# A change to a kernel

A Trainium2 kernel in raw Bass. Each change is traced through the code before it is run; then its result is given, and at the end why.

## The inputs

From the reference program:

~~~python
D_MODEL = 1024
BATCH = 1
SEQ = 256
DEPTH = 2
N_A_LAYERS = DEPTH // 2
N_B_LAYERS = DEPTH - N_A_LAYERS
LRU_WIDTH = D_MODEL
LRU_HEADS = 8
LRU_BLOCK = LRU_WIDTH // LRU_HEADS
CONV_WIDTH = 4
LRU_C = 8.0
ATTN_HEADS = 16
ATTN_HEAD_DIM = 64
ATTN_WIDTH = ATTN_HEADS * ATTN_HEAD_DIM
Q_BLOCK = 128
PEER_HEADS = 8
PEER_NKEYS = 128
PEER_EXPERTS = PEER_NKEYS * PEER_NKEYS
PEER_TOPK = 16
PEER_QDIM = 256
PEER_HALF = PEER_QDIM // 2
PEER_CHUNK = 128
PLE_DIM = 256
EPS = 1e-6
DEPTH_2 = 1
D_ATTN = D_MODEL // 2
HEAD_DIM_A = 64
N_HEADS_A = D_ATTN // HEAD_DIM_A
DILATED_PAIRS = ((128, 1), (512, 4), (2048, 16))
D_REC = D_MODEL - D_ATTN
HGRN_EXPAND = 128
N_HEADS_R = D_REC // HGRN_EXPAND
HEAD_DIM_R = D_REC // N_HEADS_R
HGRN_CHUNK = 32
D_FORGET = N_HEADS_R * HGRN_EXPAND
D_IN = 3 * D_ATTN + 2 * D_FORGET + 2 * D_REC
N_EXPERTS = 32
TOP_K = 4
D_FF = D_MODEL
SWIGLU_LIMIT = 7.0
SWIGLU_ALPHA = 1.702
MOE_BLOCK = 128
_drawn_inputs = setup_inputs
def setup_inputs(seed=0):
    out = dict(first_inputs(seed))
    for name, value in second_inputs(seed + 1).items():
        if name != "x":
            out[name + "_2"] = value
    return out
def setup_inputs(seed=0):
    import zlib
    import numpy as np
    out = dict(_drawn_inputs(seed))
    spreads = {}
    factors = {'a_b_r': 5.425,
     'a_b_i': 5.209,
     'norm_ffn': 2.799,
     'norm_ple': 4.641,
     'hgrn_lb_2': 3.028,
     'hgrn_norm_w_2': 2.674,
     'g_post_ffn_2': 3.97,
     'b_router_2': 2.669,
     'b_gu_2': 8.0,
     'b_down_2': 8.0}
    for name, (base, spread) in spreads.items():
        noise = np.random.default_rng([zlib.crc32(name.encode()), seed]).standard_normal(out[name].shape)
        drawn = base * np.exp(spread * noise) if base else spread * noise
        out[name] = __import__('jax').numpy.asarray(drawn.astype(out[name].dtype))
    for name, factor in factors.items():
        out[name] = (out[name] * factor).astype(out[name].dtype)
    return out
~~~

## The kernel

This version passes the check below. Parts that the changes do not touch are left out, as marked.

~~~python
from contextlib import ExitStack
import numpy as np
# ... lines 3 to 8 stand in the diff
ACT = mybir.ActivationFunctionType
AX = mybir.AxisListType
P = 128
T = 256
TT = T // P
D = 1024
KC = D // P
EPS = 1e-6
HEADS = 16
PH = 8
NK = 128
TOPK = 16
E2 = 32
# ... lines 22 to 28 stand in the diff
STREAM = (
    ("a_in", 4, "AA"), ("a_gates", 1, "A" * 8), ("a_out", 2, "DD"),
# ... lines 31 to 35 left out
    ("ada", 12, "DD"), ("mix_in", 7, ("AA", "AA", "AA", "DD", "AA", "AA", "DD")), ("mix_out", 2, "DD"),
    ("moe", 6, ("D", "D", "D", "DAAA", "A", "A")),
# ... lines 38 to 54 stand in the diff
        "ada0", "ada1", "ada2", "ada3", "ada4", "ada5")
# ... lines 56 to 58 left out
def constant_tables():
# ... lines 60 to 75 left out
    iota = np.tile(np.arange(32, dtype=np.float32), (P, 1))
    small = np.concatenate([np.eye(P, dtype=np.float32), np.tile(np.arange(P, dtype=np.float32), (P, 1))], 1)
    late = np.concatenate([mask, tri, one, neg, cnt, rec, reset, iota], 1)
# ... lines 79 to 85 stand in the diff
    with ExitStack() as ctx:
        def sb(name, shape, dt=F32):
            return ctx.enter_context(nc.sbuf_tensor(name, shape, dt))
        def sem(name):
# ... lines 90 to 97 stand in the diff
        vecs = sb("vecs", [P, len(VECS), 8])
        ss = sb("ss", [P, 2])
        ms = sb("ms", [P, 2])
# ... lines 101 to 114 stand in the diff
        cabf = sb("cabf", [P, 2, TOPK])
        tiny = sb("tiny", [P, 16, 8])
# ... lines 117 to 137 stand in the diff
        lru = [region(8448 + 2048 * i, KC, T) for i in range(6)]
        gate_sb = region(2048, TT, D)
# ... lines 140 to 201 left out
        sgm = region(14848, 2, 2, P)
# ... lines 203 to 209 stand in the diff
        x_loaded = sem("x_loaded")
        small_loaded = sem("small_loaded")
        var_ready, std_ready, hs_ready = sem("var_ready"), sem("std_ready"), sem("hs_ready")
        turned, xT_ready = sem("turned"), sem("xT_ready")
        pads_ready, conv_ready, spl_ready = sem("pads_ready"), sem("conv_ready"), sem("spl_ready")
        expl_ready = sem("expl_ready")
        tanh_ready, sqrt_ready, gated_ready = sem("tanh_ready"), sem("sqrt_ready"), sem("gated_ready")
# ... lines 217 to 223 stand in the diff
        o_done, o_taken = sem("o_done"), sem("o_taken")
        cond_sig, cond_ready, diag_ready, row_done, row_taken = (
            sem("cond_sig"), sem("cond_ready"), sem("diag_ready"), sem("row_done"), sem("row_taken"))
        silu_sig, silu_taken = sem("silu_sig"), sem("silu_taken")
        da_done, da_in, da_exp, da_p, da_turned, da_copied, da_o, da_taken = [sem(f"dil_{n}") for n in (
            "scores", "max", "exp", "probs", "turned", "copied", "out", "taken")]
        lb_in, lb_sig, f_ready, logf_ready, b_ready, eb_ready, kd_ready = [sem(f"rec_{n}") for n in (
            "lb_in", "lb_sig", "f", "logf", "b", "exp", "kd")]
        kdt_done, kdt_taken, am_done, am_taken, delta_done, state_ready, ro_done = [sem(f"rec_{n}") for n in (
            "kdt_done", "kdt_taken", "am_done", "am_taken", "delta_done", "state", "out")]
        moe_loaded, logits_done, gexp2_in, gexp2_out, g_ready, gT_done, gT_ready, bd_done, act_ready, sig_ready = [
            sem(f"moe_{n}") for n in ("loaded", "logits", "exp_in", "exp_out", "gates", "gates_turned", "gatesT",
                                      "bias_out", "act", "sigmoid")]
        blocks_ready, first_S, gather0_done, gather0_taken, S_ready, moe_done = [sem(f"moe_{n}") for n in (
            "blocks", "first_onehot", "gather0_done", "gather0_taken", "onehot", "done")]
        member_ready, ranks_done = sem("moe_member"), sem("moe_ranks")
        y_ready, out_stored = sem("y_ready"), sem("out_stored")
        block = ctx.enter_context(nc.Block())
# ... lines 242 to 269 stand in the diff
            load(FIRST["a_gates"], d["a_gates"], words=16 * P)
# ... lines 271 to 279 left out
            n0 = FIRST["moe"]
            w = d["moe"]
            for s in range(RING):
# ... lines 283 to 302 stand in the diff
                    pe.wait_ge(act_took if TILE_ENGINE[m - 3] == "A" else dve_took, TILE_NTH[m - 3])
            def features(stage, s, rhs, free=bank_free, extra=0, n=None):
                n = FIRST[stage] + s if n is None else n
                w = slot_in(n, extra).rearrange("p (k f) -> p k f", k=KC)
                m = ENDS[n] - 2
                for t in range(2):
                    free(m + t)
                    for f in range(2):
                        c = (2 * t + f) * P
                        for k in range(KC):
                            mm = pe.matmul(psum[:, (m + t) % 3, f * T:(f + 1) * T], w[:, k, c:c + P], rhs[:, k, :],
                                           start=(k == 0), stop=(k == KC - 1))
                    mm.then_inc(tile_done, 1)
            def tokens(stage, s, lhs, free=bank_free, extra=0, n=None):
# ... lines 317 to 319 left out
                for t in range(TT):
# ... lines 321 to 324 left out
                    mm.then_inc(tile_done, 1)
            def turn(i, src=hs):
                pe.wait_ge(hs_ready, 2 * (i + 1))
                for b in range(4):
                    for k in range(2):
                        for t in range(TT):
                            c = (2 * b + k) * P
# ... lines 332 to 337 stand in the diff
            for s in range(4):
                features("a_in", s, xT)
# ... lines 340 to 352 left out
            def peer(l, i):
                turn(i)
                pe.wait_ge(xT_ready, 4 * (i + 1) + 4 * l)
# ... lines 356 to 359 left out
                pe.wait_ge(act_took, TILE_NTH[m - 1])
                for g in range(8):
                    bank_free(m + g)
                    for f in range(4):
                        j = 4 * (g % 4) + f
# ... lines 365 to 412 stand in the diff
                for s in range(2):
                    tokens(f"ple_gate{l}", s, xT)
# ... lines 415 to 536 left out
            for c in range(7):
# ... lines 538 to 544 left out
                if c in (2, 6):
                    t = c // 4
                    pe.wait_ge(state_ready, 4 * (c + 1))
                    for a in range(REC_HEADS):
                        o = psum[:, 6 + t, a * P:(a + 1) * P]
                        pe.matmul(o, am[:, a, t, :], vr[:, t, a * P:(a + 1) * P], start=True, stop=False,
                                  skip_group_check=True)
# ... lines 552 to 606 left out
            n0, m0 = FIRST["moe"], tile0("moe")
            n = pe.value_load(blocks[0:1, 0:1], min_val=E2, max_val=2 * E2)
            with pe.Fori(0, n) as i:
                def free(m):
                    j = m - m0
                    if j < 3:
                        pe.wait_ge(act_took, i * 5 + (TILE_NTH[m + 6] - 5))
                    elif TILE_ENGINE[m - 3] == "A":
                        pe.wait_ge(act_took, i * 5 + TILE_NTH[m - 3])
# ... lines 616 to 627 stand in the diff
                        scatter(False)
# ... lines 629 to 632 left out
                mm.then_inc(tile_done, 1)
                free(m0 + 5)
                free(m0 + 6)
                for mm in gather(lambda b: (m0 + 5 + b) % 3):
# ... lines 637 to 647 stand in the diff
            spread(4)
        @block.scalar
        def _(act):
            act.dma_start(small[:], d["small"]).then_inc(small_loaded, 16)
            act.dma_start(vecs[:], d["vecs"]).then_inc(small_loaded, 16)
            def tile_in(m, plus=0):
                act.wait_ge(tile_done, plus + (m + 1))
                return psum[:, m % 3, :]
            def root(i):
                act.wait_ge(var_ready, i + 1)
# ... lines 658 to 663 stand in the diff
            m = tile0("a_in")
            for g in range(4):
                act.activation(gy[:, 2 * g:2 * g + 2, :], two(tile_in(m + g)), ACT.Gelu_apprx_tanh).then_inc(act_took, 1)
            act.wait_ge(pads_ready, 1)
            for g in range(4, 8):
                act.activation(xb[:, 2 * g - 8:2 * g - 6, 3:3 + T], two(tile_in(m + g)), ACT.Copy).then_inc(act_took, 1)
# ... lines 670 to 684 left out
            def peer(l, i):
                root(i)
                m = tile0(f"peer_q{l}")
                for g in range(8):
                    act.activation(qT[:, 2 * g:2 * g + 2, :], two(tile_in(m + g)), ACT.Copy).then_inc(act_took, 1)
                m = tile0(f"peer_keys{l}")
# ... lines 691 to 720 stand in the diff
                m = tile0(f"ple_gate{l}")
                for g in range(4):
                    act.activation(gate_sb[:, g % 2, (g // 2) * 512:(g // 2 + 1) * 512], tile_in(m + g),
                                   ACT.Sigmoid).then_inc(act_took, 1)
# ... lines 725 to 801 left out
            m = tile0("moe")
# ... lines 803 to 818 left out
        def _(dve):
            def tile_in(m, plus=0):
                dve.wait_ge(tile_done, plus + (m + 1))
                return psum[:, m % 3, :]
# ... lines 823 to 838 left out
            def gains(i, gain, gain2=None, shift=None):
                for b in range(4):
# ... lines 841 to 846 left out
                    if shift is None:
                        j.then_inc(xT_ready, 1)
                if gain2 is not None:
                    dve.drain().then_inc(xT_ready, 4)
                if shift is not None:
                    dve.drain()
# ... lines 853 to 858 stand in the diff
            dve.drain()
# ... lines 860 to 925 left out
            def peer(l, i):
# ... lines 927 to 984 stand in the diff
                    dve.tensor_reduce(sums[:, t, :], cval[:, t], AX.X, ALU.add)
# ... lines 986 to 992 left out
                dve.wait_ge(pick_turned, l + 1)
# ... lines 994 to 1007 stand in the diff
                    x = acts[:, :, bass.ds(at, 4)]
# ... lines 1009 to 1015 left out
                for g in range(60, 64):
# ... lines 1017 to 1022 stand in the diff
                        o = h[:, t, c * 512:(c + 1) * 512]
                        dve.tensor_tensor(o, o, psum[:, 4 + 2 * t + c, :], ALU.add)
                dve.drain()
            def ple(l, i):
# ... lines 1027 to 1030 left out
                dve.wait_ge(act_took, TILE_NTH[m - 1])
# ... lines 1032 to 1298 left out
            m = tile0("moe")
# ... lines 1300 to 1333 left out
        def _(pool):
# ... lines 1335 to 1346 left out
def kernel(**inputs):
# ... lines 1348 to 1361 left out
    out["peer_wq"] = np.stack([_columns(w) for w in a["peer_w_q"]])
# ... lines 1363 to 1369 stand in the diff
    out["ple_proj"] = np.ascontiguousarray(
# ... lines 1371 to 1374 left out
    out["bo"] = _columns(a["b_w_o"][0])
# ... lines 1376 to 1385 stand in the diff
    out["br"] = a["b_router_2"]
# ... lines 1387 to 1392 left out
~~~

## The check

Each version is built for the chip and then run in the instruction-level simulator with its race detector on. The run must end, and the outputs must be finite and agree with the reference within bounds. A version can fail by a data race, a semaphore race, a deadlock, NaN or inf, wrong values, a read of memory that it has not written, or a refusal by the build. The simulator fills memory that was never written with NaN and refuses most reads of bytes that still belong to an earlier tile.

## Change 1, to the kernel above

~~~diff
--- before.py
+++ after.py
@@ -3,6 +3,7 @@
 import concourse.bass as bass
 from concourse import mybir
 F32 = mybir.dt.float32
+F32R = mybir.dt.float32r
 U32 = mybir.dt.uint32
 I32 = mybir.dt.int32
 ALU = mybir.AluOpType
@@ -22,7 +23,10 @@
 DIL_HEADS = 8
 REC_HEADS = 4
 CHUNK = 32
-RING = 3
+RING = 2
+UNIT = 512
+UNITS = 8
+PARTS = 3
 SLOT = 4096
 NEG = -3.0e38
 SC = 0.125
@@ -38,17 +42,19 @@
 )
 BLOCK_TILES = 9
 def stream_plan():
-    first, ends, engine, nth = {}, [], [], []
+    first, ends, engine, nth, unit = {}, [], [], [], {}
     count = {"A": 0, "D": 0, "-": 0}
     for stage, slots, who in STREAM:
         first[stage] = len(ends)
+        if stage.startswith(("peer_u", "peer_v")):
+            unit[stage] = UNITS * 32 * len(unit)
         for s in range(slots):
             for e in (who[s] if isinstance(who, tuple) else who):
                 count[e] += 1
                 engine.append(e)
                 nth.append(count[e])
             ends.append(len(engine))
-    return first, ends, engine, nth
+    return first, ends, engine, nth, unit
 VECS = ("norm_mix0", "norm_mix1", "kv_norm", "norm_ffn0", "norm_ffn1", "norm_ple0", "norm_ple1", "final_norm",
         "conv0", "conv1", "conv2", "conv3", "conv_b", "b_r", "b_i", "lam",
         "g_pre_mix", "g_post_mix", "g_pre_ffn", "g_post_ffn", "mix_norm", "c", "lb",
@@ -79,7 +85,8 @@
     assert late.shape[1] == C_END
     return small, late
 def build(nc, d):
-    FIRST, ENDS, TILE_ENGINE, TILE_NTH = stream_plan()
+    FIRST, ENDS, TILE_ENGINE, TILE_NTH, FIRST_UNIT = stream_plan()
+    SPLIT = {FIRST[k] + s: FIRST_UNIT[k] + UNITS * s for k in FIRST_UNIT for s in range(32)}
     def tile0(stage):
         s = FIRST[stage]
         return ENDS[s - 1] if s else 0
@@ -90,8 +97,21 @@
             return ctx.enter_context(nc.semaphore(name))
         ring = sb("ring", [P, RING, SLOT])
         big = sb("big", [P, 32768])
+        def region(at, *shape):
+            n = int(np.prod(shape))
+            v = big[:, at:at + n]
+            if len(shape) == 2:
+                return v.rearrange("p (a b) -> p a b", a=shape[0])
+            if len(shape) == 3:
+                return v.rearrange("p (a b c) -> p a b c", a=shape[0], b=shape[1])
+            return v
         h = sb("h", [P, TT, D])
-        xT = sb("xT", [P, KC, T])
+        xT = region(20480, KC, T)
+        whi = sb("whi", [P, PARTS, UNIT], F32R)
+        wlo = sb("wlo", [P, PARTS, UNIT], F32R)
+        xhi = sb("xhi", [P, KC * T], F32R)
+        xlo = sb("xlo", [P, KC * T], F32R)
+        zero = sb("zero", [P, P])
         small = sb("small", [P, 2 * P])
         ident = small[:, 0:P]
         iota = small[:, P:2 * P]
@@ -101,14 +121,15 @@
         std = sb("std", [P, 2])
         rstd = sb("rstd", [P, 2])
         pick = sb("pick", [P, 3, TT, P])
-        pickT = sb("pickT", [P, 3, T])
+        scratch = sb("scratch", [P, 3 * T])
+        pickT = scratch[:].rearrange("p (a b) -> p a b", a=3)
         cval = sb("cval", [P, TT, PH, TOPK])
         sv = sb("sv", [P, 2, TOPK])
         si = sb("si", [P, 2, TOPK], U32)
         sif = sb("sif", [P, 2, TOPK])
-        keys_in = sb("keys_in", [P, 2, NK])
-        work = sb("work", [P, TOPK, TOPK])
-        cand = sb("cand", [P, TOPK, TOPK])
+        keys_in = scratch[:, 0:T].rearrange("p (a b) -> p a b", a=2)
+        work = scratch[:, T:2 * T].rearrange("p (a b) -> p a b", a=TOPK)
+        cand = scratch[:, 2 * T:3 * T].rearrange("p (a b) -> p a b", a=TOPK)
         cv = sb("cv", [P, TOPK])
         ci = sb("ci", [P, TOPK], U32)
         cab = sb("cab", [P, 2, TOPK], U32)
@@ -117,21 +138,15 @@
         psum = ctx.enter_context(nc.psum_tensor("psum", [P, 8, 512], F32))
         def V8(name):
             return vecs[:, V[name], :]
-        def region(at, *shape):
-            n = int(np.prod(shape))
-            v = big[:, at:at + n]
-            if len(shape) == 2:
-                return v.rearrange("p (a b) -> p a b", a=shape[0])
-            if len(shape) == 3:
-                return v.rearrange("p (a b c) -> p a b c", a=shape[0], b=shape[1])
-            return v
         hs = region(0, TT, D)
         acts = region(0, NK, T)
         scores = region(112 * T, TT, 16, NK)
         qT = region(96 * T, 16, T)
-        xflat = xT[:].rearrange("p a b -> p (a b)")
-        hot = xflat.rearrange("p (b r k n) -> p b r k n", b=2, r=2, k=4)
-        vstage = xflat.rearrange("p (b c) -> p b c", b=2)
+        xh3, xl3 = (v[:].rearrange("p (k t) -> p k t", k=KC) for v in (xhi, xlo))
+        hot1 = xhi[:, 0:1024].rearrange("p (b k n) -> p b k n", b=2, k=4)
+        hot2 = [v.rearrange("p (b k n) -> p b k n", b=2, k=4) for v in (xhi[:, 1024:2048], xlo[:, 0:1024])]
+        gate_hi = xlo[:, 1024:1024 + T]
+        vhi, vlo = (v[:].rearrange("p (b c) -> p b c", b=2) for v in (xhi, xlo))
         gy = region(2048, KC, T)
         xb = region(4096, KC, T + 3)
         xc = region(4096 + KC * (T + 3), KC, T)
@@ -203,7 +218,12 @@
         lin = region(15360, 2, 2, P)
         row2 = region(16384, D)
         acc = region(18432, TT, D)
-        loaded = [sem(f"slot_loaded{i}") for i in range(RING)]
+        loaded = [sem(f"half_loaded{i}") for i in range(2 * RING)]
+        half_done = sem("half_done")
+        hi_ready, lo_ready = sem("hi_ready"), sem("lo_ready")
+        part_room = sem("part_room")
+        xhi_ready, xlo_ready, vhi_ready, vlo_ready = sem("xhi_ready"), sem("xlo_ready"), sem("vhi_ready"), sem("vlo_ready")
+        hot1_ready = sem("hot1_ready")
         tile_done = sem("tile_done")
         act_took = sem("act_took")
         dve_took = sem("dve_took")
@@ -217,7 +237,7 @@
         topk_done, gexp_in, gexp_out = sem("topk_done"), sem("gexp_in"), sem("gexp_out")
         pick_ready, pick_turned, pickT_ready = sem("pick_ready"), sem("pick_turned"), sem("pickT_ready")
         hot_ready, wmat_done, gated_acts = sem("hot_ready"), sem("wmat_done"), sem("gated_acts")
-        vstage_ready, residual_ready = sem("vstage_ready"), sem("residual_ready")
+        zero_ready = sem("zero_ready")
         p_loaded, late_loaded = sem("p_loaded"), sem("late_loaded")
         z_done, zabs_ready, zlog_ready, lm_ready = sem("z_done"), sem("zabs_ready"), sem("zlog_ready"), sem("lm_ready")
         suffix_done, aexp_in, aexp_out, a_ready = sem("suffix_done"), sem("aexp_in"), sem("aexp_out"), sem("a_ready")
@@ -242,28 +262,35 @@
         @block.sync
         def _(sp):
             sp.dma_start(h[:], d["x"][0].rearrange("(a p) d -> p a d", p=P)).then_inc(x_loaded, 16)
-            def load(n, src, words=SLOT, free_at=None):
-                if n >= RING:
-                    sp.wait_ge(tile_done, ENDS[n - RING] if free_at is None else free_at)
-                sp.dma_start(ring[:, n % RING, 0:words], src).then_inc(loaded[n % RING], 16)
+            def half(n, f, src, words=SLOT):
+                at = f * words // 2
+                sp.dma_start(ring[:, n % RING, at:at + words // 2], src[:, at:at + words // 2]).then_inc(
+                    loaded[2 * (n % RING) + f], 16)
+            def load(n, src, words=SLOT):
+                b = n - RING
+                for f in range(2):
+                    if b in SPLIT:
+                        sp.wait_ge(lo_ready, SPLIT[b] + UNITS // 2 * (f + 1))
+                    elif b >= 0 and f == 0:
+                        sp.wait_ge(tile_done, ENDS[b])
+                    half(n, f, src, words)
             def plain(stage, w):
                 for s in range(w.shape[0]):
                     load(FIRST[stage] + s, w[s])
-            def long(stage, w, slots, body):
-                n0 = FIRST[stage]
+            def experts(stage, w):
+                n0, u0 = FIRST[stage], FIRST_UNIT[stage]
                 for s in range(RING):
                     load(n0 + s, w[s])
-                rolled = (slots - RING) // body * body
-                with sp.Fori(0, rolled // body) as i:
-                    for j in range(body):
-                        load(n0 + RING + j, w[i * body + (RING + j)], free_at=i * (2 * body) + ENDS[n0 + j])
-                for s in range(RING + rolled, slots):
-                    load(n0 + s, w[s])
+                with sp.Fori(0, 15) as i:
+                    for s in range(RING):
+                        for f in range(2):
+                            sp.wait_ge(lo_ready, i * (RING * UNITS) + (u0 + UNITS * s + UNITS // 2 * (f + 1)))
+                            half(n0 + s, f, w[i * RING + (s + RING)])
             def peer(l):
                 plain(f"peer_q{l}", d["peer_wq"][l])
                 load(FIRST[f"peer_keys{l}"], d["keys"][l], words=16 * NK)
-                long(f"peer_u{l}", d["peer_u"][l], 32, RING)
-                long(f"peer_v{l}", d["peer_v"][l], 32, RING)
+                experts(f"peer_u{l}", d["peer_u"][l])
+                experts(f"peer_v{l}", d["peer_v"][l])
                 plain(f"ple_gate{l}", d["ple_gate"][l])
                 load(FIRST[f"ple_proj{l}"], d["ple_proj"][l], words=2 * D)
             plain("a_in", d["a_in"])
@@ -283,20 +310,26 @@
                 load(n0 + s, w[0, s])
             sp.wait_ge(blocks_ready, 1)
             n = sp.value_load(blocks[0:1, 0:1], min_val=E2, max_val=2 * E2)
+            def turn_of(s, i, src):
+                sp.wait_ge(half_done, i * 6 + (s + 1))
+                half(n0 + s, 0, src)
+                sp.wait_ge(tile_done, i * BLOCK_TILES + ENDS[n0 + s])
+                half(n0 + s, 1, src)
             with sp.Fori(0, n - 1) as i:
-                for s in range(RING):
-                    load(n0 + RING + s, w[i % E2, RING + s], free_at=i * BLOCK_TILES + ENDS[n0 + s])
-                for s in range(RING):
-                    load(n0 + 2 * RING + s, w[(i + 1) % E2, s], free_at=i * BLOCK_TILES + ENDS[n0 + RING + s])
-            for s in range(RING):
-                load(n0 + RING + s, w[E2 - 1, RING + s], free_at=(n - 1) * BLOCK_TILES + ENDS[n0 + s])
+                for s in range(4):
+                    turn_of(s, i, w[i % E2, s + 2])
+                for s in range(4, 6):
+                    turn_of(s, i, w[(i + 1) % E2, s - 4])
+            for s in range(4):
+                turn_of(s, n - 1, w[E2 - 1, s + 2])
             sp.wait_ge(y_ready, TT)
             sp.dma_start(d["out"][0].rearrange("(a p) d -> p a d", p=P), hs).then_inc(out_stored, 16)
             sp.wait_ge(out_stored, 16)
         @block.tensor
         def _(pe):
-            def slot_in(n, extra=0):
-                pe.wait_ge(loaded[n % RING], extra + 16 * (n // RING + 1))
+            def slot_in(n, extra=0, halves=(0, 1)):
+                for f in halves:
+                    pe.wait_ge(loaded[2 * (n % RING) + f], extra + 16 * (n // RING + 1))
                 return ring[:, n % RING, :]
             def bank_free(m):
                 if m >= 3 and TILE_ENGINE[m - 3] != "-":
@@ -332,6 +365,10 @@
                             mm = pe.transpose(psum[:, 4 + b, k * T + t * P:k * T + (t + 1) * P],
                                               src[:, t, c:c + P], ident)
                     mm.then_inc(turned, 1)
+            def unit(j, plus=0):
+                pe.wait_ge(lo_ready, plus + (j + 1))
+                return whi[:, j % PARTS, :], wlo[:, j % PARTS, :]
+            pe.sem_inc(part_room, 2)
             pe.wait_ge(small_loaded, 32)
             turn(0)
             pe.wait_ge(xT_ready, 4)
@@ -365,48 +402,70 @@
                         mm = pe.matmul(psum[:, (m + g) % 3, f * P:(f + 1) * P], qT[:, j, (g // 4) * P:(g // 4 + 1) * P],
                                        w[:, j * NK:(j + 1) * NK], start=True, stop=True)
                     mm.then_inc(tile_done, 1)
-                n0, m0 = FIRST[f"peer_u{l}"], tile0(f"peer_u{l}")
-                with pe.Fori(0, 10) as it:
-                    def free(m):
-                        pe.wait_ge(act_took, it * 6 + TILE_NTH[m - 3])
-                    for s in range(RING):
-                        features(None, s, xT, free=free, extra=it * 16, n=n0 + s)
-                for s in range(30, 32):
-                    features(f"peer_u{l}", s, xT)
+                m0, u0 = tile0(f"peer_u{l}"), FIRST_UNIT[f"peer_u{l}"]
+                pe.wait_ge(xlo_ready, l + 1)
+                def u_slots(slots, it=0):
+                    for s in range(slots):
+                        for t in range(2):
+                            m = m0 + 2 * s + t
+                            pe.wait_ge(act_took, it * 12 + TILE_NTH[m - 3])
+                            for f in range(2):
+                                o = psum[:, m % 3, f * T:(f + 1) * T]
+                                for c in range(2):
+                                    j = u0 + UNITS * s + 4 * t + 2 * f + c
+                                    hi, lo = unit(j, it * 48)
+                                    for k in range(4):
+                                        w = slice(k * P, (k + 1) * P)
+                                        mm = pe.matmul(o, hi[:, w], xh3[:, 4 * c + k, :], start=(c + k == 0), stop=False)
+                                        if k == 0:
+                                            mm.then_inc(part_room, 1)
+                                        pe.matmul(o, hi[:, w], xl3[:, 4 * c + k, :], start=False, stop=False)
+                                        mm = pe.matmul(o, lo[:, w], xh3[:, 4 * c + k, :], start=False,
+                                                       stop=(c == 1 and k == 3))
+                            mm.then_inc(tile_done, 1)
+                with pe.Fori(0, 5) as it:
+                    u_slots(6, it)
+                m0, u0 = m0 + 60, u0 + 240
+                u_slots(2)
                 pe.wait_ge(pick_ready, l + 1)
                 for r in range(3):
                     for t in range(TT):
                         c = (r % 2) * T + t * P
                         mm = pe.transpose(psum[:, 4 + r // 2, c:c + P], pick[:, r, t, :], ident)
                 mm.then_inc(pick_turned, 1)
-                pe.wait_ge(pickT_ready, l + 1)
                 with pe.Fori(0, 16) as it:
                     for g in range(4):
                         pe.wait_ge(hot_ready, it * 4 + (64 * l + g + 1))
                         for k in range(4):
-                            mm = pe.matmul(psum[:, 4 + g, k * P:(k + 1) * P], hot[:, g % 2, 0, k, :],
-                                           hot[:, g % 2, 1, k, :], start=True, stop=True)
+                            o = psum[:, 4 + g, k * P:(k + 1) * P]
+                            pe.matmul(o, hot1[:, g % 2, k, :], hot2[0][:, g % 2, k, :], start=True, stop=False)
+                            mm = pe.matmul(o, hot1[:, g % 2, k, :], hot2[1][:, g % 2, k, :], start=False, stop=True)
                         mm.then_inc(wmat_done, 1)
-                n0 = FIRST[f"peer_v{l}"]
-                def v_slot(s, n, at, extra=0, first=False, last=False):
-                    pe.wait_ge(vstage_ready, at)
-                    w = slot_in(n, extra)
-                    for e in range(4):
-                        for t in range(TT):
-                            for c in range(2):
-                                mm = pe.matmul(psum[:, 4 + 2 * t + c, :],
-                                               vstage[:, s % 2, e * T + t * P:e * T + (t + 1) * P],
-                                               w[:, e * D + c * 512:e * D + (c + 1) * 512],
-                                               start=first and e == 0, stop=last and e == 3, skip_group_check=True)
-                        if e % 2:
-                            mm.then_inc(tile_done, 1)
-                for s in range(2):
-                    v_slot(s, n0 + s, 32 * l + s + 1, first=(s == 0))
-                with pe.Fori(0, 4) as it:
-                    for s in range(2, 8):
-                        v_slot(s, n0 + s, it * 6 + (32 * l + s + 1), extra=it * 32)
-                for s in range(26, 32):
-                    v_slot(s, n0 + s, 32 * l + s + 1, last=(s == 31))
+                u0 = FIRST_UNIT[f"peer_v{l}"]
+                pe.wait_ge(vlo_ready, 32 * l + 1)
+                pe.wait_ge(zero_ready, 1)
+                for b in range(4):
+                    pe.matmul(psum[:, 4 + b, :], zero[:], h[:, 0, 0:512], start=True, stop=False, skip_group_check=True)
+                def v_slots(slots, s0, it=0, last=False):
+                    for s in range(slots):
+                        pe.wait_ge(vlo_ready, it * 6 + (32 * l + s0 + s + 1))
+                        for q in range(UNITS):
+                            e, c = q // 2, q % 2
+                            hi, lo = unit(u0 + UNITS * (s0 + s) + q, it * 48)
+                            for t in range(TT):
+                                x = slice(e * T + t * P, e * T + (t + 1) * P)
+                                o = psum[:, 4 + 2 * t + c, :]
+                                end = last and s == slots - 1 and e == 3
+                                mm = pe.matmul(o, vhi[:, s % 2, x], hi, start=False, stop=False, skip_group_check=True)
+                                if t == 0:
+                                    mm.then_inc(part_room, 1)
+                                pe.matmul(o, vlo[:, s % 2, x], hi, start=False, stop=False, skip_group_check=True)
+                                mm = pe.matmul(o, vhi[:, s % 2, x], lo, start=False, stop=end, skip_group_check=True)
+                            if q % 4 == 3:
+                                mm.then_inc(tile_done, 1)
+                with pe.Fori(0, 5) as it:
+                    v_slots(6, 0, it)
+                v_slots(2, 30, last=True)
             def ple(l, i):
                 turn(i)
                 pe.wait_ge(xT_ready, 4 * (i + 1) + 4 * l)
@@ -616,12 +675,15 @@
                     else:
                         pe.wait_ge(dve_took, i * 4 + TILE_NTH[m - 3])
                 for s in range(4):
-                    w = slot_in(n0 + s, i * 32).rearrange("p (k f) -> p k f", k=KC)
                     free(m0 + s)
                     for f in range(4):
+                        if f % 2 == 0:
+                            w = slot_in(n0 + s, i * 48, (f // 2,)).rearrange("p (g k f) -> p g k f", g=4, k=KC)
                         for k in range(KC):
-                            mm = pe.matmul(psum[:, (m0 + s) % 3, f * P:(f + 1) * P], w[:, k, f * P:(f + 1) * P],
+                            mm = pe.matmul(psum[:, (m0 + s) % 3, f * P:(f + 1) * P], w[:, f, k, :],
                                            xgT[:, k, :], start=(k == 0), stop=(k == KC - 1))
+                        if f == 1:
+                            mm.then_inc(half_done, 1)
                     mm.then_inc(tile_done, 1)
                     if s == 0:
                         pe.wait_ge(act_took, i * 5 + (TILE_NTH[m0 + 8] - 5))
@@ -637,11 +699,14 @@
                     mm.then_inc(tile_done, 1)
                 pe.wait_ge(act_ready, i * 4 + 4)
                 for s in range(4, 6):
-                    w = slot_in(n0 + s, i * 32).rearrange("p (k f) -> p k f", k=KC)
                     m = m0 + 3 + s
                     free(m)
                     for k in range(KC):
+                        if k % 4 == 0:
+                            w = slot_in(n0 + s, i * 48, (k // 4,)).rearrange("p (k f) -> p k f", k=KC)
                         mm = pe.matmul(psum[:, m % 3, :], actT[:, k, :], w[:, k, :], start=(k == 0), stop=(k == KC - 1))
+                        if k == 3:
+                            mm.then_inc(half_done, 1)
                     mm.then_inc(tile_done, 1)
             pe.wait_ge(act_took, n * 5 + (TILE_NTH[m0 + 8] - 5))
             scatter(True).then_inc(moe_done, 1)
@@ -658,6 +723,13 @@
                 act.activation(std[:], ms[:], ACT.Sqrt).then_inc(std_ready, 1)
             def two(x):
                 return x.rearrange("p (a b) -> p a b", a=2)
+            def high(j, n, f, it=None):
+                plus, extra = (0, 0) if it is None else (it * 48, it * 48)
+                if f % 4 == 0:
+                    act.wait_ge(loaded[2 * (n % RING) + f // 4], extra + 16 * (n // RING + 1))
+                act.wait_ge(part_room, plus + (j + 1))
+                act.activation(whi[:, j % PARTS, :], ring[:, n % RING, f * UNIT:(f + 1) * UNIT],
+                               ACT.Copy).then_inc(hi_ready, 1)
             act.wait_ge(spl_ready, 1)
             act.activation(tiny[:, 1, :], tiny[:, 0, :], ACT.Exp, scale=-1.0).then_inc(expl_ready, 1)
             root(0)
@@ -691,30 +763,49 @@
                 for g in range(8):
                     act.activation(scores[:, g // 4, 4 * (g % 4):4 * (g % 4) + 4, :],
                                    tile_in(m + g).rearrange("p (a b) -> p a b", a=4), ACT.Copy).then_inc(act_took, 1)
-                m = tile0(f"peer_u{l}")
+                act.wait_ge(xT_ready, 4 * (i + 1) + 4 * l)
+                act.activation(xhi[:], xT.rearrange("p a b -> p (a b)"), ACT.Copy).then_inc(xhi_ready, 1)
+                m, n0, u0 = tile0(f"peer_u{l}"), FIRST[f"peer_u{l}"], FIRST_UNIT[f"peer_u{l}"]
                 flat = acts.rearrange("p a b -> p (a b)")
-                with act.Fori(0, 9) as it:
-                    for g in range(6):
-                        act.activation(flat[:, bass.ds(it * (6 * 512) + g * 512, 512)], tile_in(m + g, it * 6),
-                                       ACT.Gelu_apprx_tanh).then_inc(act_took, 1)
-                for g in range(54, 64):
-                    if g == 56:
-                        act.wait_ge(topk_done, l + 1)
-                    act.activation(flat[:, g * 512:(g + 1) * 512], tile_in(m + g),
-                                   ACT.Gelu_apprx_tanh).then_inc(act_took, 1)
+                for j in range(PARTS):
+                    high(u0 + j, n0, j)
+                def u_slots(slots, s0, it=None):
+                    for s in range(s0, s0 + slots):
+                        for q in range(UNITS):
+                            j = UNITS * s + q + PARTS
+                            high(u0 + j, n0 + j // UNITS, j % UNITS, it)
+                            if q % 4 == 3:
+                                g = 2 * s + q // 4
+                                at = g * 512 if it is None else it * (12 * 512) + g * 512
+                                x = tile_in(m + g, 0 if it is None else it * 12)
+                                act.activation(flat[:, bass.ds(at, 512)], x, ACT.Gelu_apprx_tanh).then_inc(act_took, 1)
+                with act.Fori(0, 4) as it:
+                    u_slots(6, 0, it)
+                act.wait_ge(topk_done, l + 1)
+                u_slots(8, 24)
                 act.wait_ge(gexp_in, l + 1)
                 act.activation(cval[:], cval[:], ACT.Exp).then_inc(gexp_out, 1)
+                act.wait_ge(pickT_ready, 2 * l + 1)
+                act.activation(gate_hi, scratch[:, 2 * T:3 * T], ACT.Copy).then_inc(pickT_ready, 1)
                 act.wait_ge(gated_acts, 64 * (l + 1))
-                mv = tile0(f"peer_v{l}")
-                for s in range(2):
-                    act.activation(vstage[:, s, :], flat[:, s * D:(s + 1) * D], ACT.Copy).then_inc(vstage_ready, 1)
+                n0, u0 = FIRST[f"peer_v{l}"], FIRST_UNIT[f"peer_v{l}"]
+                def stage(b, at):
+                    act.activation(vhi[:, b, :], flat[:, bass.ds(at, D)], ACT.Copy).then_inc(vhi_ready, 1)
+                def v_slots(slots, s0, it=None):
+                    for s in range(s0, s0 + slots):
+                        for q in range(UNITS):
+                            j = UNITS * s + q + PARTS
+                            if j < 256:
+                                high(u0 + j, n0 + j // UNITS, j % UNITS, it)
+                            if q == 1 and s < 31:
+                                stage((s + 1) % 2, (s + 1) * D if it is None else it * (6 * D) + (s + 1) * D)
+                stage(0, 0)
                 with act.Fori(0, 5) as it:
-                    for s in range(2, 8):
-                        act.wait_ge(tile_done, it * 12 + (mv + 2 * (s - 2) + 2))
-                        act.activation(vstage[:, s % 2, :], flat[:, bass.ds(it * (6 * D) + s * D, D)],
-                                       ACT.Copy).then_inc(vstage_ready, 1)
+                    v_slots(6, 0, it)
+                v_slots(2, 30)
             def ple(l, i):
-                act.wait_ge(vstage_ready, 32 * (l + 1))
+                act.wait_ge(vhi_ready, 32 * (l + 1))
+                act.wait_ge(vlo_ready, 32 * (l + 1))
                 act.dma_start(pT, d["pT"][l]).then_inc(p_loaded, 16)
                 act.dma_start(late, d["late"]).then_inc(late_loaded, 16)
                 root(i)
@@ -853,6 +944,11 @@
                     for b in range(4):
                         o = xT[:, 2 * b:2 * b + 2, :]
                         dve.tensor_tensor(o, o, wide(shift[:, 2 * b:2 * b + 2], T), ALU.add).then_inc(xT_ready, 1)
+            def low(j, n, f, it=None):
+                dve.wait_ge(hi_ready, (0 if it is None else it * 48) + (j + 1))
+                dve.tensor_tensor(wlo[:, j % PARTS, :], ring[:, n % RING, f * UNIT:(f + 1) * UNIT],
+                                  whi[:, j % PARTS, :].bitcast(F32), ALU.subtract).then_inc(lo_ready, 1)
+            dve.memset(zero[:], 0.0).then_inc(zero_ready, 1)
             dve.wait_ge(small_loaded, 32)
             nl, t0, e1, s1, s2, pl = (tiny[:, i, :] for i in (2, 0, 1, 3, 4, 5))
             dve.tensor_scalar(nl, V8("lam"), -1.0, None, ALU.mult)
@@ -927,58 +1023,90 @@
                 scales(i, h)
                 scaled()
                 gains(i, V8(f"norm_ffn{l}"))
+                dve.wait_ge(xhi_ready, l + 1)
+                dve.tensor_tensor(xlo[:], xT.rearrange("p a b -> p (a b)"), xhi[:].bitcast(F32),
+                                  ALU.subtract).then_inc(xlo_ready, 1)
                 dve.wait_ge(act_took, TILE_NTH[tile0(f"peer_keys{l}") + 7])
                 sflat = scores.rearrange("p a b c -> p (a b c)")
                 cvflat = cval[:].rearrange("p a b c -> p (a b c)")
                 pflat = [pick[:, r].rearrange("p a b -> p (a b)") for r in range(3)]
                 iota16 = iota[:, 0:TOPK]
-                wflat, cflat = work[:].rearrange("p a b -> p (a b)"), cand[:].rearrange("p a b -> p (a b)")
-                def best16(vals, idx, src, scratch):
+                wflat, cflat = work.rearrange("p a b -> p (a b)"), cand.rearrange("p a b -> p (a b)")
+                def best16(vals, idx, src, spare):
                     dve.max(vals[:, 0:8], src)
                     dve.drain()
+                    yield 1
                     dve.max_index(idx[:, 0:8], vals[:, 0:8], src)
-                    dve.match_replace(out=scratch, in_to_replace=vals[:, 0:8], in_values=src, imm_value=NEG)
-                    dve.drain()
-                    dve.max(vals[:, 8:16], scratch)
-                    dve.drain()
-                    dve.max_index(idx[:, 8:16], vals[:, 8:16], scratch)
-                with dve.Fori(0, TT * PH) as it:
-                    dve.tensor_copy(keys_in[:].rearrange("p a b -> p (a b)"), sflat[:, bass.ds(it * 256, 256)])
-                    dve.drain()
+                    dve.match_replace(out=spare, in_to_replace=vals[:, 0:8], in_values=src, imm_value=NEG)
+                    dve.drain()
+                    yield 1
+                    dve.max(vals[:, 8:16], spare)
+                    dve.drain()
+                    dve.max_index(idx[:, 8:16], vals[:, 8:16], spare)
+                def topk(at):
+                    dve.tensor_copy(keys_in.rearrange("p a b -> p (a b)"), sflat[:, bass.ds(at(256), 256)])
+                    dve.drain()
+                    yield 1
                     for half in range(2):
-                        best16(sv[:, half, :], si[:, half, :], keys_in[:, half, :], wflat[:, half * P:(half + 1) * P])
-                    dve.drain()
+                        yield from best16(sv[:, half, :], si[:, half, :], keys_in[:, half, :], wflat[:, half * P:(half + 1) * P])
+                    dve.drain()
+                    yield 1
                     dve.tensor_copy(sif[:], si[:])
-                    dve.tensor_tensor(cand[:], sv[:, 0, :].unsqueeze(2).to_broadcast([P, TOPK, TOPK]),
+                    dve.tensor_tensor(cand, sv[:, 0, :].unsqueeze(2).to_broadcast([P, TOPK, TOPK]),
                                       sv[:, 1, :].unsqueeze(1).to_broadcast([P, TOPK, TOPK]), ALU.add)
                     dve.drain()
-                    best16(cv, ci, cflat, wflat)
-                    dve.drain()
-                    dve.tensor_copy(cvflat[:, bass.ds(it * TOPK, TOPK)], cv[:])
+                    yield 1
+                    yield from best16(cv, ci, cflat, wflat)
+                    dve.drain()
+                    yield 1
+                    dve.tensor_copy(cvflat[:, bass.ds(at(TOPK), TOPK)], cv[:])
                     dve.tensor_single_scalar(cab[:, 0, :], ci[:], 4, ALU.logical_shift_right)
                     dve.tensor_single_scalar(cab[:, 1, :], ci[:], 15, ALU.bitwise_and)
                     dve.drain()
+                    yield 1
                     dve.tensor_copy(cabf[:], cab[:])
                     dve.drain()
+                    yield 1
                     for half in range(2):
                         w = work if half else cand
-                        dve.tensor_tensor(w[:], iota16.unsqueeze(1).to_broadcast([P, TOPK, TOPK]),
+                        dve.tensor_tensor(w, iota16.unsqueeze(1).to_broadcast([P, TOPK, TOPK]),
                                           cabf[:, half, :].unsqueeze(2).to_broadcast([P, TOPK, TOPK]), ALU.is_equal)
                     dve.drain()
+                    yield 1
                     for half in range(2):
                         w = work if half else cand
-                        dve.tensor_tensor(w[:], w[:], sif[:, half, :].unsqueeze(1).to_broadcast([P, TOPK, TOPK]),
+                        dve.tensor_tensor(w, w, sif[:, half, :].unsqueeze(1).to_broadcast([P, TOPK, TOPK]),
                                           ALU.mult)
                     dve.drain()
+                    yield 1
                     for half in range(2):
                         w = work if half else cand
-                        dve.tensor_reduce(pflat[half][:, bass.ds(it * TOPK, TOPK)], w[:], AX.X, ALU.add)
-                    dve.drain()
-                for t in range(TT):
-                    dve.tensor_tensor(pick[:, 2, t].rearrange("p (a b) -> p a b", a=PH), cval[:, t],
-                                      cval[:, t, :, 0:1].to_broadcast([P, PH, TOPK]), ALU.subtract)
+                        dve.tensor_reduce(pflat[half][:, bass.ds(at(TOPK), TOPK)], w, AX.X, ALU.add)
+                    dve.drain()
+                    yield 1
+                def topk_end():
+                    for t in range(TT):
+                        dve.tensor_tensor(pick[:, 2, t].rearrange("p (a b) -> p a b", a=PH), cval[:, t],
+                                          cval[:, t, :, 0:1].to_broadcast([P, PH, TOPK]), ALU.subtract)
+                    dve.drain()
+                    dve.tensor_copy(cval[:].rearrange("p a b c -> p (a b c)"), pflat[2]).then_inc(gexp_in, 1)
+                n0, u0 = FIRST[f"peer_u{l}"], FIRST_UNIT[f"peer_u{l}"]
+                for j in range(PARTS):
+                    low(u0 + j, n0, j)
+                with dve.Fori(0, 4) as it:
+                    for r in range(4):
+                        steps = topk(lambda n: it * (4 * n) + r * n)
+                        for q in range(12):
+                            j = 12 * r + q + PARTS
+                            low(u0 + j, n0 + j // UNITS, j % UNITS, it)
+                            for _ in range(2 if q < 11 else 99):
+                                if next(steps, 0) == 0:
+                                    break
                 dve.drain().then_inc(topk_done, 1)
-                dve.tensor_copy(cval[:].rearrange("p a b c -> p (a b c)"), pflat[2]).then_inc(gexp_in, 1)
+                for j in range(192 + PARTS, 256 + PARTS):
+                    if j == 192 + 8:
+                        topk_end()
+                    low(u0 + j, n0 + j // UNITS, j % UNITS)
                 dve.wait_ge(gexp_out, l + 1)
                 sums = tiny[:, 7:9, :]
                 for t in range(TT):
@@ -994,14 +1122,18 @@
                 dve.tensor_copy(pickT[:, 0:2, :], two(psum[:, 4, :]))
                 dve.tensor_copy(pickT[:, 2, :], psum[:, 5, 0:T])
                 dve.drain().then_inc(pickT_ready, 1)
+                dve.wait_ge(pickT_ready, 2 * l + 2)
+                dve.tensor_tensor(pickT[:, 2, :], pickT[:, 2, :], gate_hi.bitcast(F32), ALU.subtract)
+                dve.drain().then_inc(hot1_ready, 1)
                 dve.wait_ge(act_took, TILE_NTH[tile0(f"peer_v{l}") - 1])
                 dve.wait_ge(tile_done, tile0(f"peer_v{l}"))
-                kflat = pickT[:].rearrange("p a b -> p (a b)")
+                kflat = scratch
                 def one_hot(g, at):
                     for k in range(4):
-                        dve.tensor_scalar(hot[:, g % 2, 0, k, :], iota, kflat[:, bass.ds(at + k, 1)], None, ALU.is_equal)
-                        i = dve.tensor_scalar(hot[:, g % 2, 1, k, :], iota, kflat[:, bass.ds(at + (T + k), 1)],
-                                              kflat[:, bass.ds(at + (2 * T + k), 1)], ALU.is_equal, ALU.mult)
+                        dve.tensor_scalar(hot1[:, g % 2, k, :], iota, kflat[:, bass.ds(at + k, 1)], None, ALU.is_equal)
+                        for part, gates in ((0, gate_hi.bitcast(F32)), (1, kflat[:, 2 * T:3 * T])):
+                            i = dve.tensor_scalar(hot2[part][:, g % 2, k, :], iota, kflat[:, bass.ds(at + (T + k), 1)],
+                                                  gates[:, bass.ds(at + k, 1)], ALU.is_equal, ALU.mult)
                     i.then_inc(hot_ready, 1)
                 def gate(g, at, n):
                     dve.wait_ge(wmat_done, n)
@@ -1017,6 +1149,27 @@
                     if g < 63:
                         one_hot(g + 1, 4 * (g + 1))
                     gate(g, 4 * g, 64 * l + g + 1)
+                n0, u0 = FIRST[f"peer_v{l}"], FIRST_UNIT[f"peer_v{l}"]
+                aflat = acts.rearrange("p a b -> p (a b)")
+                def stage(s, at, plus=0):
+                    dve.wait_ge(vhi_ready, plus + (32 * l + s + 1))
+                    dve.tensor_tensor(vlo[:, s % 2, :], aflat[:, bass.ds(at, D)], vhi[:, s % 2, :].bitcast(F32),
+                                      ALU.subtract).then_inc(vlo_ready, 1)
+                def v_slots(slots, s0, it=None):
+                    for s in range(s0, s0 + slots):
+                        for q in range(UNITS):
+                            j = UNITS * s + q + PARTS
+                            if j < 256:
+                                low(u0 + j, n0 + j // UNITS, j % UNITS, it)
+                            if q == 3 and s < 31:
+                                if it is None:
+                                    stage(s + 1, (s + 1) * D)
+                                else:
+                                    stage(s + 1, it * (6 * D) + (s + 1) * D, it * 6)
+                stage(0, 0)
+                with dve.Fori(0, 5) as it:
+                    v_slots(6, 0, it)
+                v_slots(2, 30)
                 dve.wait_ge(tile_done, ENDS[FIRST[f"peer_v{l}"] + 31])
                 for t in range(TT):
                     for c in range(2):
@@ -1363,7 +1516,7 @@
     out["keys"] = np.ascontiguousarray(
         a["peer_sub_keys"].reshape(2, 16, NK, P).transpose(0, 3, 1, 2)).reshape(2, P, 16 * NK)
     out["peer_u"] = np.ascontiguousarray(
-        a["peer_u"].reshape(2, P, 32, 4, KC, P).transpose(0, 2, 5, 4, 3, 1)).reshape(2, 32, P, SLOT)
+        a["peer_u"].reshape(2, P, 32, 4, KC, P).transpose(0, 2, 5, 3, 4, 1)).reshape(2, 32, P, SLOT)
     out["peer_v"] = np.ascontiguousarray(
         a["peer_v"].reshape(2, P, 32, SLOT).transpose(0, 2, 1, 3))
     out["ple_gate"] = np.stack([_columns(w) for w in a["ple_w_gate"]])
@@ -1376,10 +1529,10 @@
     out["ada"] = _columns(a["w_ada_2"][0])
     out["mix_in"] = _columns(a["w_in_2"][0])
     out["mix_out"] = _columns(a["w_out_2"][0])
-    moe = np.empty((E2, 6, P, KC, 512), np.float32)
-    moe[:, 0:4] = a["w_gu_2"][0].reshape(E2, KC, P, 2, 4, 256).transpose(0, 4, 2, 1, 3, 5).reshape(E2, 4, P, KC, 512)
-    moe[:, 4:6] = a["w_down_2"][0].reshape(E2, KC, P, 2, 512).transpose(0, 3, 2, 1, 4)
-    out["moe"] = moe.reshape(E2, 6, P, SLOT)
+    moe = np.empty((E2, 6, P, SLOT), np.float32)
+    moe[:, 0:4] = a["w_gu_2"][0].reshape(E2, KC, P, 2, 4, 2, P).transpose(0, 4, 2, 3, 5, 1, 6).reshape(E2, 4, P, SLOT)
+    moe[:, 4:6] = a["w_down_2"][0].reshape(E2, KC, P, 2, 512).transpose(0, 3, 2, 1, 4).reshape(E2, 2, P, SLOT)
+    out["moe"] = moe
     out["bgu"] = np.ascontiguousarray(a["b_gu_2"][0].reshape(E2, 16, P).transpose(2, 0, 1))
     out["bdn"] = a["b_down_2"][0]
     out["wr"] = np.ascontiguousarray(a["w_router_2"][0].reshape(KC, P, E2).transpose(1, 0, 2))
~~~

### Trace

1. The diff in order.
   - F32R is added, RING goes 3→2, and UNIT=512, UNITS=8 and PARTS=3 are new. `stream_plan` returns unit bases, and SPLIT maps slots to units.
   - Memory: xT moves into `big` at 20480. New tensors are whi, wlo, xhi, xlo, zero and scratch; pickT, keys_in, work and cand become views of scratch.
   - The views hot1, hot2, gate_hi, vhi and vlo lie over xhi/xlo.
   - Semaphores: half loads, half_done, hi_ready, lo_ready, part_room, xhi/xlo_ready, vhi/vlo_ready, hot1_ready, zero_ready.
   - SP: half loads, `experts`, `turn_of`.
   - PE: `unit`, `sem_inc(part_room, 2)`, three-product u and v matmuls, two-product one-hot matmuls, zero matmuls in banks 4–7, MoE half waits.
   - ACT: `high`, the new u and v loops, gate_hi.
   - DVE: `low`, top-k as a generator, the new stage.
   - Host: the peer_u and moe layouts.

2. Space, in bytes per partition: ring 32768, big 131072, h 8192, whi+wlo 12288, xhi+xlo 16384, zero 512, small 1024, vecs 29·32=928, ss/ms/std/rstd 32, pick 3072, scratch 3072, cval 1024, sv/si/sif 384, cv/ci/cab/cabf 384, tiny 512, modv 192. The sum is 211840. The usable amount is 224−16 KiB, about 208 KiB, so it fits with a little under 1,000 left.

3. Does xT at 20480..22528 collide in the peer stage? qT is 24576..28672 and scores are 28672..32768, so neither meets it. acts reaches 20480 at tile 40. PE starts u only after `pe.wait_ge(xlo_ready, l + 1)`, and that follows the ACT and DVE copies of xT, so the overwrite is ordered. lru[5] spans 18688..20736 and shares 256 words with xT; its uses are left out.

4. Expert loads. In the Fori, slot s+2+2i is loaded into half f after `lo_ready` ≥ i·16 + u0 + 8s + 4(f+1). Trip 0, s=0, f=0 waits for 4 units, which are exactly that half. Trip 14, s=1, f=1 waits for u0+240, which is slot 29 complete, and loads slot 31. `low` waits for `hi_ready`, so ACT's read of the half is covered too. The counts agree.

5. MoE. A block has 6 slots, 3 per ring place, hence i·48. half_done rises 6 times a block, matching `i * 6 + (s + 1)`. The layout (g k f) puts g=0,1 in half 0, and the host transpose (0,4,2,3,5,1,6) gives P,(2,2),KC,P. Slots 4 and 5 keep k=0..3 in half 0. This agrees.

6. Is reuse of whi[j % 3] safe? ACT waits `part_room` ≥ j+1. PE contributes 2 at the start and 1 at the first matmul of each unit. For unit j the value j+1 means j−1 units have begun, so unit j−2's first matmul has completed. The Trainium skill's TensorE page says matmuls start and complete in program order, so unit j−3 is finished. No overwrite occurs.

7. First trips of part_room in layer 0. high(0) needs 1 and high(1) needs 2, both present. high(2) needs 3, so it needs unit 0's first matmul. DVE's `low(0)` gives lo_ready 1, xlo is ready, and bank m0%3 was freed by the keys copies. PE runs unit 0 and the value becomes 3. In slot 0, q=3, high(6) needs 7, so unit 4 must have begun. Unit 4 is in tile 1, whose bank waits on a keys tile that is already taken. It proceeds.

8. A middle trip: it=3, s=5, q=7 gives j=50 plus 144 = 194. It needs part_room 195, so unit 192 must have begun. That unit is the first of tile 48, whose bank waits for the gelu of tile 45, already issued. DVE ends its Fori at low(194) and raises topk_done, and ACT then waits for it. This passes.

9. Last trips of u: `u_slots(8, 24)` on ACT, s=31. For q=0..4, j=251..255. For q=5, 6, 7, j=256, 257, 258, which are the first three units of peer_v (its base is u0+256). ACT needs part_room ≥ 257, 258 and 259 in turn, with u0=0.
   How many increments can PE give by then? The u loops run 5·6+2=32 slots. `if k == 0: mm.then_inc(part_room, 1)` fires once per unit over 2·2·2=8 units a slot, so 256 times. With the initial 2 the total is 258. high(256) and high(257) pass, but high(258) needs 259.

10. Where would increment 259 come from? Only from the first matmul of v unit 256, inside `v_slots`. Before it PE must pass, in order, `pe.wait_ge(pick_ready, l + 1)`, the hot_ready waits and `pe.wait_ge(vlo_ready, 32 * l + 1)`.
    - DVE's loop `for j in range(192 + PARTS, 256 + PARTS)` ends with low(258), which waits hi_ready ≥ 259. Only ACT's high(258) raises that, and DVE has not reached `dve.wait_ge(gexp_out, l + 1)` or the pick work.
    - ACT is held in high(258), ahead of the gelu of tile 63 and of `act.wait_ge(gexp_in, l + 1)`. It can raise neither gexp_out nor any vhi_ready.
    - PE is held on pick_ready, or earlier.
    The three wait in a ring.

11. Could another increment break the ring? The printed lines hold one `pe.sem_inc(part_room, 2)`, executed once before turn(0), and the two then_inc places. None lies between the last u unit and the first v unit. The one-hot loop increments only wmat_done. SP has loaded v slots 0 and 1 when lo_ready allows, but that gives no room.

12. Remaining places, briefly.
    - pickT_ready goes 2l+1 by DVE, then 2l+2 by ACT after waiting for the former, so the increments are ordered.
    - gate_hi overwrites xlo after pick_turned, which follows every u matmul on PE.
    - vhi for slot s+1 is written after high(8s+4), which implies unit 8s+2 has begun and slot s−1 is finished.
    - The top-k generator yields about 15 times, within 22+99.
    - zero is memset before zero_ready, and h is finite and not written at that time.
    - For F32R operands, ACT and DVE write F32R-typed tiles; the Trainium skill states no further rule on mixing fp32 and F32R in one accumulation.

13. Ranking. The ring in steps 9 and 10 is independent of timing: part_room stops at 258 while ACT asks for 259 at the end of layer 0's peer_u. No earlier fault was found in the printed lines. A refusal over F32R operands could come before it, and nothing printed points to one. The forecast is that the run should stop in a deadlock.

Verdict before the run: it deadlocks (chance of passing: 4 in 100).

### Result

The version deadlocked.

~~~text
DeadlockException: Deadlock detected!
simulate(): machine quiescent with 26 timeline(s) still parked — deadlock:
  core 0 I-12637: parked on SemWait { wait: SyncWait { sync_type: semaphore, id: 120, ant_name: Some("hs_ready"), wait_mode: sem_ge_imm, wait_value: Some(18), wait_reg: None }, receive_overhead_ns: 8 }
  core 0 I-12664: parked on SemWait { wait: SyncWait { sync_type: semaphore, id: 106, ant_name: Some("lo_ready"), wait_mode: sem_ge_reg, wait_value: None, wait_reg: Some("SP_tmp_155") }, receive_overhead_ns: 0 }
  core 0 I-2033: parked on SemWait { wait: SyncWait { sync_type: semaphore, id: 133, ant_name: Some("pick_ready"), wait_mode: sem_ge_imm, wait_value: Some(1), wait_reg: None }, receive_overhead_ns: 29 }
  core 0 I-6927: parked on SemWait { wait: SyncWait { sync_type: semaphore, id: 107, ant_name: Some("part_room"), wait_mode: sem_ge_imm, wait_value: Some(259), wait_reg: None }, receive_overhead_ns: 8 }
[cut]
~~~

## Why change 1 failed

Another version passed the same check. Against the failing version:

~~~diff
--- before.py
+++ after.py
@@ -311,7 +311,7 @@
             sp.wait_ge(blocks_ready, 1)
             n = sp.value_load(blocks[0:1, 0:1], min_val=E2, max_val=2 * E2)
             def turn_of(s, i, src):
-                sp.wait_ge(half_done, i * 6 + (s + 1))
+                sp.wait_ge(half_done, i * 6 + (s + 7))
                 half(n0 + s, 0, src)
                 sp.wait_ge(tile_done, i * BLOCK_TILES + ENDS[n0 + s])
                 half(n0 + s, 1, src)
@@ -369,6 +369,7 @@
                 pe.wait_ge(lo_ready, plus + (j + 1))
                 return whi[:, j % PARTS, :], wlo[:, j % PARTS, :]
             pe.sem_inc(part_room, 2)
+            pe.sem_inc(half_done, 6)
             pe.wait_ge(small_loaded, 32)
             turn(0)
             pe.wait_ge(xT_ready, 4)
@@ -773,7 +774,8 @@
                     for s in range(s0, s0 + slots):
                         for q in range(UNITS):
                             j = UNITS * s + q + PARTS
-                            high(u0 + j, n0 + j // UNITS, j % UNITS, it)
+                            if j < 256 + PARTS - 1:
+                                high(u0 + j, n0 + j // UNITS, j % UNITS, it)
                             if q % 4 == 3:
                                 g = 2 * s + q // 4
                                 at = g * 512 if it is None else it * (12 * 512) + g * 512
@@ -800,6 +802,7 @@
                             if q == 1 and s < 31:
                                 stage((s + 1) % 2, (s + 1) * D if it is None else it * (6 * D) + (s + 1) * D)
                 stage(0, 0)
+                high(u0 + PARTS - 1, n0, PARTS - 1)
                 with act.Fori(0, 5) as it:
                     v_slots(6, 0, it)
                 v_slots(2, 30)
@@ -1103,7 +1106,7 @@
                                 if next(steps, 0) == 0:
                                     break
                 dve.drain().then_inc(topk_done, 1)
-                for j in range(192 + PARTS, 256 + PARTS):
+                for j in range(192 + PARTS, 256 + PARTS - 1):
                     if j == 192 + 8:
                         topk_end()
                     low(u0 + j, n0 + j // UNITS, j % UNITS)
@@ -1167,6 +1170,7 @@
                                 else:
                                     stage(s + 1, it * (6 * D) + (s + 1) * D, it * 6)
                 stage(0, 0)
+                low(u0 + PARTS - 1, n0, PARTS - 1)
                 with dve.Fori(0, 5) as it:
                     v_slots(6, 0, it)
                 v_slots(2, 30)
~~~

The message shows `part_room` parked on 259 and PE parked on `pick_ready` for 1. In layer 0, ACT's call `u_slots(8, 24)` ends at s=31, q=7, so j = 8·31+7+3 = 258. `high` then waits `part_room` ≥ 259.

PE can have given only 2 + 32·8 = 258, from `pe.sem_inc(part_room, 2)` and one increment for each u unit. The next increment belongs to the first v unit, behind `pe.wait_ge(pick_ready, l + 1)`. DVE feeds `pick_ready` only after low(258), which needs `hi_ready` 259, and only the stuck high(258) raises that. DVE's own wait is likely in the cut part of the message. The rule comes from the code: each engine runs its own list in order, and an increment placed behind a wait cannot satisfy it.

In the repair, `if j < 256 + PARTS - 1:` and the shortened DVE range stop at unit 257. `high(u0 + PARTS - 1, n0, PARTS - 1)` and its `low` move unit 258 behind `stage(0, 0)`. PE can then pass `vlo_ready`, start unit 256 and give 259. This is a cure: the same unit is split later, and no wait is weakened. The repair also starts `half_done` at 6 and raises SP's wait on it from `s + 1` to `s + 7`. The two shifts cancel, so the counts of step 5 still hold, and this edit adds nothing to `part_room`.

A chip would be harmed too. The Trainium skill's page on debugging hangs lists an unsatisfiable set of semaphore waits as a cause of a hang. Not run on a chip.

The trace in hindsight. The forecast was right. Steps 9 and 10 decided it: 258 increments against a wait for 259, with the ring through `pick_ready`, and the message prints both waits. 

The result settles step 10's "or earlier": PE had finished all u units and stood at `pick_ready`. Step 13's doubt about an F32R refusal is settled as far as the build goes, since the program was simulated. Step 3 left one overlap with `lru[5]` open because its uses are left out. Step 12 left the mixed F32R accumulation without a rule. The later version's pass clears both for the check only.

To carry over. When a producer runs several units ahead across two consumer loops, compare the last unit it prefetches with the increments available before the second loop. Then list every wait the consumer must pass in between.
